# A change to a kernel

A Trainium2 kernel in raw Bass. Each change is traced through the code before it is run; then its result is given, and at the end why.

## The inputs

From the reference program:

~~~python
D_MODEL = 1024
BATCH = 1
SEQ = 256
DEPTH = 2
DEC_BATCH = 8
DEC_SEQ = 1
PAST_LEN = 1024
PAGE_SIZE = 128
HEAD_DIM = 64
D_MIX = D_MODEL
A_HEADS = 4
A_WIDTH = A_HEADS * HEAD_DIM
A_BRANCHES = ((128, 1), (512, 4), (2048, 16))
A_WIN = max(w for w, _ in A_BRANCHES)
B_HEADS = 8
B_KV_HEADS = 2
B_GROUP = B_HEADS // B_KV_HEADS
B_WIDTH = B_HEADS * HEAD_DIM
B_KV_WIDTH = B_KV_HEADS * HEAD_DIM
CMP_BLK = 32
SEL_BLK = 64
CMP_PER_SEL = SEL_BLK // CMP_BLK
N_SEL = 16
B_WIN = 512
FORCE_BONUS = 16.0
C_WIDTH = D_MIX - A_WIDTH - B_WIDTH
C_BLOCKS = 4
C_BLK = C_WIDTH // C_BLOCKS
CONV_W = 4
LRU_C = 8.0
D_FF = 2816
ALPHA = (2 * DEPTH) ** 0.25
BETA = (8 * DEPTH) ** -0.25
ROPE_THETA = 10000.0
Q_BLK = 128
EPS = 1e-5
SCALE = HEAD_DIM ** -0.5
IN_SPLITS = (A_WIDTH, A_WIDTH, A_WIDTH, B_WIDTH, B_KV_WIDTH, B_KV_WIDTH, B_KV_WIDTH, B_KV_WIDTH, B_KV_WIDTH, B_KV_WIDTH, 3 * B_HEADS, C_WIDTH, C_WIDTH)
IN_IS_VALUE = (0, 0, 1, 0, 0, 1, 0, 1, 0, 1, 0, 0, 0)
~~~

The reference program's inputs, by name, type and shape:

~~~text
x_prompt: float32 [1, 256, 1024]
x_sample: float32 [8, 1, 1024]
cache_a_kv: float32 [2, 8, 1024, 2, 4, 64]
cache_bc_kv: float32 [2, 80, 128, 2, 2, 64]
cache_bs_kv: float32 [2, 80, 128, 2, 2, 64]
cache_bw_kv: float32 [2, 8, 512, 2, 2, 64]
state_c_h: float32 [2, 8, 256]
state_c_conv: float32 [2, 8, 3, 256]
page_table: int32 [8, 8]
w_in: float32 [2, 1024, 2584]
b_gate: float32 [2, 24]
cmp_wk: float32 [2, 32, 64]
cmp_wv: float32 [2, 32, 64]
out_g_a: float32 [2, 256]
out_g_b: float32 [2, 512]
out_g_c: float32 [2, 256]
conv_w: float32 [2, 4, 256]
conv_b: float32 [2, 256]
lru_wr: float32 [2, 4, 64, 64]
lru_br: float32 [2, 256]
lru_wi: float32 [2, 4, 64, 64]
lru_bi: float32 [2, 256]
lru_lam: float32 [2, 256]
w_out: float32 [2, 1024, 1024]
ln_g: float32 [2, 3, 1024]
ln_b: float32 [2, 3, 1024]
ffn_wg: float32 [2, 2, 1024, 2816]
ffn_wu: float32 [2, 2, 1024, 2816]
ffn_wd: float32 [2, 2, 2816, 1024]
~~~

## The kernel

This version passes the check below. Parts that the changes do not touch are left out, as marked.

~~~python
from contextlib import ExitStack
import concourse.bass as bass
from concourse import mybir
P = 128
D_MODEL = 1024
SEQ = 256
DEPTH = 2
DEC = 8
PAST = 1024
PAGE = 128
PAGES = PAST // PAGE
HD = 64
D_FF = 2816
CMP = 32
C_WIDTH = 256
ALPHA = (2 * DEPTH) ** 0.25
EPS = 1e-5
# ... lines 18 to 24 stand in the diff
FC = D_FF // P
TT = SEQ // P
N_TOKEN_MAJOR = 2048
N_GATES = 24
C_COL = N_TOKEN_MAJOR + N_GATES
AQ, AK, AV, BQ, BC, BS, BW = 0, 256, 512, 768, 1280, 1536, 1792
SLOTS = 3
SLOT = 4096
GROUP = 256
FFN_GROUPS = D_FF // GROUP
FFN_USES = FFN_GROUPS + KC
MIX_USES = 5 + 2
LAYER_USES = 2 * FFN_USES + MIX_USES
assert LAYER_USES % SLOTS == 0
WIN_USE, WOUT_USE = FFN_USES, FFN_USES + 5
LOOPED = FFN_GROUPS // SLOTS
HALF = DEC // 2
RING = HALF
RING_W = PAGES * 256 + 4 * 256 + 2 * 512
RB, RA = HALF * 8, HALF * 4
N_SEL = PAST + 1
N_WIN = 512 + 1
N_A = 256 + 1
ALU = mybir.AluOpType
ACT = mybir.ActivationFunctionType
F32 = mybir.dt.float32
F32R = mybir.dt.float32r
I32 = mybir.dt.int32
# ... lines 53 to 72 left out
class Tally:
# ... lines 74 to 78 left out
    def now(self, sem):
        return self.n.get(sem, 0)
def build(nc, x_prompt, x_sample, cache_a_kv, cache_bc_kv, cache_bs_kv, cache_bw_kv, state_c_h, state_c_conv,
# ... lines 82 to 87 left out
    with ctx:
# ... lines 89 to 147 left out
        assert (WIN_USE + 4) % SLOTS == (WOUT_USE + 2) % SLOTS == SLOTS - 1
# ... lines 149 to 185 left out
        def half_of(k, half):
            down = (k % (WOUT_USE + 2)) >= FFN_GROUPS and not WIN_USE <= k < WOUT_USE
# ... lines 188 to 193 left out
        def high(k, half):
            place = 2 + (k - WIN_USE) % 2 if WIN_USE <= k < WOUT_USE else k % SLOTS
# ... lines 196 to 213 left out
        v_full, v_free = sem("v_full"), sem("v_free")
        a_full, a_free = sem("a_full"), sem("a_free")
        s_full, s_free = sem("s_full"), sem("s_free")
# ... lines 217 to 222 left out
        prod_ready, cmp_ready, masked, exps, probs_ready, pv_done = (
            sem("prod_ready"), sem("cmp_ready"), sem("masked"), sem("exps"), sem("probs_ready"), sem("pv_done"))
# ... lines 225 to 230 left out
        kt_used, scores_read = sem("kt_used"), sem("scores_read")
# ... lines 232 to 250 left out
        def used(l, k):
            if k < 0:
                l, k = l - 1, k + LAYER_USES
            if k == WIN_USE:
                return a_full, l * A_LAYER + 2
            if k <= WIN_USE + 4 and k > WIN_USE:
                return v_full, V_START + l * V_LAYER + (5, 8, 11, 15)[k - WIN_USE - 1]
            if k in (WOUT_USE, WOUT_USE + 1):
                return y_full, (3 * l + 1) * KC + 4 * (k - WOUT_USE + 1)
            j = k > WOUT_USE
            g = k - (WOUT_USE + 2) * j
            if g < FFN_GROUPS:
                return up_full, (2 * l + j) * FC + 2 * (g + 1)
            return y_full, (3 * l + 2 * j) * KC + g - FFN_GROUPS + 1
        block = ctx.enter_context(nc.Block())
        @block.sync
        def _(sp):
            bc_count, ring_count = [0], [0]
            sp.dma_start(pt_sb[:, :], page_table.rearrange("b p -> (b p)").unsqueeze(0)).then_inc(page_in, 16)
            sp.dma_start(stage[:, 0:TT, :], x_prompt[0].rearrange("(t p) d -> p t d", p=P)).then_inc(x_in, 16)
            sp.dma_start(stage[0:DEC, TT, :], x_sample.rearrange("b s d -> (b s) d")).then_inc(x_in, 16)
            sp.dma_start(consts[:, 0:2 * P], table[:, 0:2 * P]).then_inc(consts_in, 16)
            sp.wait_ge(page_in, 16)
            def load_slot(l, k, parts):
                if l * LAYER_USES + k >= SLOTS:
                    sp.wait_ge(*used(l, k - SLOTS))
                for dst, src in parts:
                    sp.dma_start(dst, src).then_inc(landed[k % SLOTS], 16)
# ... lines 279 to 282 left out
            def load_ring(l, b, parts=range(4)):
                s = b % RING
                for part in parts:
                    if part == 0:
                        ring_count[0] += 1
                        if ring_count[0] > RING:
                            sp.wait_ge(ring_used, ring_count[0] - RING)
                    if part < 2:
                        for p in range(part * 4, part * 4 + 4):
                            page = sp.value_load(pt_sb[0:1, b * PAGES + p:b * PAGES + p + 1], min_val=0, max_val=n_pool - 1)
                            sp.dma_start(ring[:, s, p * 256:(p + 1) * 256],
                                         cache_bs_kv[l, bass.ds(page, 1)].rearrange("o r a h d -> (o r) (a h d)"))\
                                .then_inc(ring_in[s], 16)
                    if part == 2:
                        sp.dma_start(ring[:, s, 2048:3072].rearrange("p (t n) -> p t n", t=4),
                                     cache_bw_kv[l, b].rearrange("(t p) a h d -> p t (a h d)", p=P)).then_inc(ring_in[s], 16)
                    if part == 3:
                        rows_a = cache_a_kv[l, b].rearrange("r a h d -> r (a h d)")
                        sp.dma_start(ring[:, s, 3072:3584], rows_a[PAST - P:PAST, :]).then_inc(ring_in[s], 16)
                        sp.dma_start(ring[0:96, s, 3584:4096],
                                     rows_a[512:896, :].rearrange("(p s) n -> p s n", s=4)[:, 0, :]).then_inc(ring_in[s], 16)
                        sp.dma_start(ring[96:P, s, 3584:4096],
                                     rows_a[0:512, :].rearrange("(p s) n -> p s n", s=16)[:, 0, :]).then_inc(ring_in[s], 16)
            def load_bc(l, b, part):
                n = bc_count[0]
                bc_count[0] += 1
                if n >= 2:
                    sp.wait_ge(bc_used, n - 1)
                for i in range(4):
                    p = part * 4 + i
                    page = sp.value_load(pt_sb[0:1, b * PAGES + p:b * PAGES + p + 1], min_val=0, max_val=n_pool - 1)
                    sp.dma_start(bc_pages[:, n % 2, i, :],
                                 cache_bc_kv[l, bass.ds(page, 1)].rearrange("o r a h d -> (o r) (a h d)"))\
                        .then_inc(bc_in[n % 2], 16)
            def ffn(l, j, base):
                for g in range(SLOTS):
                    load_slot(l, base + g, ffn_parts(l, j, base + g, slice(g * GROUP, (g + 1) * GROUP)))
                    if l + j + g == 0:
                        sp.dma_start(consts[:, 2 * P:], table[:, 2 * P:]).then_inc(table_in, 16)
                with sp.Fori(1, LOOPED) as i:
                    for s in range(SLOTS):
                        sp.wait_ge(up_full, (2 * l + j) * FC + 2 * (s - SLOTS + 1) + i * (2 * SLOTS))
                        for dst, src in ffn_parts(l, j, base + s, bass.ds(i * (SLOTS * GROUP) + s * GROUP, GROUP)):
                            sp.dma_start(dst, src).then_inc(landed[(base + s) % SLOTS], 16)
                for g in range(LOOPED * SLOTS, FFN_GROUPS):
                    load_slot(l, base + g, ffn_parts(l, j, base + g, slice(g * GROUP, (g + 1) * GROUP)))
                wd = ffn_wd[l, j].rearrange("(c p) d -> p c d", p=P)
                for g in range(KC):
                    k = base + FFN_GROUPS + g
                    dst = slot(k)[:, 0:FC * P].rearrange("p (c d) -> p c d", c=FC)
                    load_slot(l, k, [(dst[:, a:a + FC // 2, :], wd[:, a:a + FC // 2, g * P:(g + 1) * P])
                                     for a in (0, FC // 2)])
            for l in range(DEPTH):
                ffn(l, 0, 0)
                w = w_in[l].rearrange("(c p) n -> p c n", p=P)
                def load_w_in(g, *halves):
                    col = slice((g - 1) * 512, g * 512) if g else slice(C_COL, C_COL + 512)
                    dst = slot(WIN_USE + g).rearrange("p (c n) -> p c n", c=KC)
                    for half in halves:
                        load_slot(l, WIN_USE + g, [(dst[:, half * 4:half * 4 + 4, :], w[:, half * 4:half * 4 + 4, col])])
                def load_pages(a, b):
                    for m in range(a, b):
                        load_bc(l, m // 2, m % 2)
                        if m in (4, 5):
# ... lines 347 to 360 stand in the diff
                    sp.wait_ge(v_full, V_START + (l - 1) * V_LAYER + 24)
                sp.dma_start(gate_w[:, :, :], w[:, :, N_TOKEN_MAJOR:C_COL]).then_inc(gate_w_in, 16)
# ... lines 363 to 369 stand in the diff
                for g in range(2):
                    dst = slot(WOUT_USE + g).rearrange("p (c n) -> p c n", c=KC)
                    col = slice(g * 512, (g + 1) * 512)
                    rows_b = wo[256:768, col].rearrange("(k g d) n -> k d g n", k=2, g=4)
                    load_slot(l, WOUT_USE + g, [
                        (dst[:, 0:2, :], wo[0:256, col].rearrange("(c p) n -> p c n", p=P)),
                        (dst[0:HD, 2:6, :], rows_b[0]), (dst[HD:P, 2:6, :], rows_b[1]),
                        (dst[:, 6:8, :], wo[768:1024, col].rearrange("(c p) n -> p c n", p=P))])
                for b in range(HALF, DEC):
                    load_ring(l, b)
                sp.wait_ge(mix_ready, l + 1)
                ffn(l, 1, WOUT_USE + 2)
        @block.gpsimd
        def _(pool):
            pool.memset(lru_w[:, :, :], 0.0).then_inc(cleared, 1)
            pool.memset(warm[:, :], 1.0).then_inc(warm_ready, 1)
            seen = Tally()
            for l in range(DEPTH):
                r0, r1 = rows[:, 2 * l, :], rows[:, 2 * l + 1, :]
                for at_, src in ((0, ln_g[l].rearrange("i (c p) -> (i c) p", p=P)),
                                 (24, ln_b[l].rearrange("i (c p) -> (i c) p", p=P)),
                                 (48, out_g_a[l].rearrange("(c p) -> c p", p=P)),
                                 (54, out_g_c[l].rearrange("(c p) -> c p", p=P)),
                                 (56, conv_w[l].rearrange("j (c p) -> (j c) p", p=P)),
                                 (64, conv_b[l].rearrange("(c p) -> c p", p=P)),
                                 (66, lru_br[l].rearrange("(c p) -> c p", p=P)),
                                 (68, lru_bi[l].rearrange("(c p) -> c p", p=P)),
                                 (70, lru_lam[l].rearrange("(c p) -> c p", p=P))):
# ... lines 398 to 452 left out
        def _(pe):
            seen, made = Tally(), Tally()
            def bank_v():
                n = made.next("v tiles")
# ... lines 457 to 459 left out
            def bank_a():
                n = made.next(a_full)
# ... lines 462 to 464 left out
            def bank_s():
                n = made.next(s_full)
                if n > 3:
                    pe.wait_ge(s_free, n - 3)
# ... lines 469 to 488 left out
            def ffn(l, j, base):
                f = 2 * l + j
                pe.wait_ge(v_free, made.now("v tiles"))
# ... lines 492 to 547 left out
            def mix(l):
# ... lines 549 to 566 left out
                k = WIN_USE
# ... lines 568 to 577 left out
                for g in range(4):
                    k = WIN_USE + 1 + g
                    for t in range(3):
                        r, col, _ = rows_of(t)
                        out = bank_v()
                        for c in range(KC):
                            last = product(out[0:r, :], mix_x_high[:, c, col], mix_x_low[:, c, col],
                                           *parts_of(k, c, slice(0, 512)), c == 0, c == KC - 1)
                        last.then_inc(v_full, 1)
                        compress()
                    if g == 0:
                        pe.wait_ge(lru_w_in, 16 * 8 * (l + 1))
                        pe.wait_ge(xc_ready, l + 1)
                        for c in range(2):
                            for i in range(2):
                                out = bank_a()
                                mm(out[:, 0:TOK], lru_w[:, c * 2 + i, :], xc[:, c, :], start=True, stop=True)\
                                    .then_inc(a_full, 1)
                    if g == 2:
                        pe.wait_ge(finals_ready, l + 1)
                        out = bank_v()
                        nc.tensor.transpose(out[0:36, 0:P], finals[:, 0, :], ident)
                        nc.tensor.transpose(out[0:36, P:2 * P], finals[:, 1, :], ident).then_inc(v_full, 1)
                        compress()
                pe.wait_ge(tok_ready, 12 * (l + 1))
                for n, col_t in enumerate((AQ, AQ + P, AK, AK + P, BQ, BQ + P, BQ + 2 * P, BQ + 3 * P, BS, BW)):
                    out = bank_v() if n % 2 else bank_a()
                    for t in range(3):
                        r, col, src = rows_of(t)
                        last = nc.tensor.transpose(out[:, col], src[:, col_t:col_t + P], ident[0:r, 0:r])
# ... lines 608 to 619 stand in the diff
                    g = 0 if c < 2 else 1 if c < 6 else 2
                    mm(banks[4 + g][:, 0:TOK], mean_w, squares[:, c % 2, :], start=c in (0, 2, 6), stop=c in (1, 5, 7))\
                        .then_inc(rms_stat, 1)
                def project(g, out):
                    k = WOUT_USE + g // 4
                    if g % 4 == 0:
                        pe.wait_ge(landed[k % SLOTS], landed_value(l, k))
                    w = slot(k).rearrange("p (c n) -> p c n", c=KC)
                    for c in range(KC):
                        if g == 0:
                            pe.wait_ge(yn_ready, l * KC + c + 1)
                        last = mm(out, w[:, c, (g % 4) * P:(g % 4 + 1) * P], mixed[:, c, :], start=(c == 0), stop=(c == KC - 1))
                    return last
                residual(3 * l + 1, project)
            feats_tiles = [0, 0]
            opened = [None]
            def prompt_start(l):
                pe.wait_ge(a_free, feats_tiles[0])
                pe.wait_ge(v_free, feats_tiles[1])
                pe.wait_ge(prod_ready, l + 1)
                out = bank_v()
                for t in range(TT):
                    part(out[:, 4 * t:4 * t + 4], prod_c[:, t, 0:P], table_of("sel4"), start=(t == 0), stop=False)
                rep = table_of("selrep").rearrange("p (t n) -> p t n", t=TT)
                for t in range(TT):
                    last = part(out[0:HD, P:2 * P], rep[:, t, :], prod_c[:, t, P:2 * P], start=False, stop=(t == 1))
                last.then_inc(v_full, 1)
                pe.wait_ge(gate_w_in, 16 * (l + 1))
                pe.wait_ge(x_restored, l + 1)
                for t in range(3):
                    r, col, _ = rows_of(t)
                    out = bank_v()
                    for c in range(KC):
                        last = mm(out[0:r, 0:N_GATES], x[:, c, col], gate_w[:, c, :], start=(c == 0), stop=(c == KC - 1))
                    last.then_inc(v_full, 1)
                pe.wait_ge(cmp_out, l + 1)
                out = bank_v()
                for hf in range(2):
                    last = nc.tensor.transpose(out[:, hf * P:(hf + 1) * P], kcmp_rows[:, hf, :], ident)
# ... lines 659 to 665 stand in the diff
                    def scores(u):
                        out = bank_s()[:, :].rearrange("p (b n) -> p b n", b=2)
                        for i in range(2):
                            if u < 2:
                                a, q, key = u * HD, i, 2 + i
                            else:
                                a, q, key = ((u - 2) % 2) * HD, 4 + (u - 2) // 2, 8 + i
                            last = part(out[:, i, 0:nk], feats[a:a + HD, q, q_cols], feats[a:a + HD, key, 0:nk],
                                        start=(i == 0), stop=(i == 1))
                        last.then_inc(s_full, 1)
                    def turn(u):
                        pe.wait_ge(probs_ready, done + u + 1 + (2 * l + qb + 1))
                        out = bank_a()
                        for i in range(2):
                            for kt in range(qb + 1):
                                n = i * (qb + 1) + kt
                                last = nc.tensor.transpose(out[:, n * P:(n + 1) * P],
                                                           probs[:, (done + u) % 3, i, kt * P:(kt + 1) * P], ident)
                        last.then_inc(a_full, 1)
                        turned[u] = made.now(a_full)
                    turned = {}
                    def values(u):
                        pe.wait_ge(a_free, turned[u])
                        pt = probs_t[:, (done + u) % 2, :]
                        if u < 2:
                            if u == 0:
                                opened[0] = bank_v()
                            out = opened[0]
                            for i in range(2):
                                for kt in range(qb + 1):
                                    n = i * (qb + 1) + kt
                                    v = AV + (2 * i + u) * HD
                                    last = part(out[u * HD:(u + 1) * HD, i * P:(i + 1) * P], tokens[:, kt, v:v + HD],
                                                pt[:, n * P:(n + 1) * P], start=(i == 0 and kt == 0), stop=(kt == qb))
# ... lines 700 to 706 left out
                        for i, base in enumerate((BS, BW)):
                            for kt in range(qb + 1):
                                n = i * (qb + 1) + kt
                                v = base + P + kv * HD
                                last = part(out[kv * HD:(kv + 1) * HD, 0:P], tokens[:, kt, v:v + HD],
                                            pt[:, n * P:(n + 1) * P], start=False, stop=(i == 1 and kt == qb))
                        last.then_inc(pv_done, 1)
                    for k in range(0 if ua else 2):
                        out = bank_s()
                        for g in range(4):
                            last = part(out[:, g * 8:g * 8 + 8], feats[k * HD:(k + 1) * HD, 4 + g, q_cols],
                                        kcmp[k * HD:(k + 1) * HD, :], start=(g == 0), stop=(g == 3))
                        last.then_inc(s_full, 1)
                    scores(ua)
                    scores(ua + 1)
                    if ua == 0:
                        pe.wait_ge(probs_ready, done + 1 + (2 * l + qb))
                        out = bank_a()
                        nc.tensor.transpose(out[0:HD, 0:P], pc[:, :], ident).then_inc(a_full, 1)
                    for u in range(ua, ub):
                        if u + 2 < ub:
                            scores(u + 2)
                        turn(u)
                        if u > ua:
                            values(u - 1)
                    values(ub - 1)
            def sample_scores(l, hf):
# ... lines 734 to 741 stand in the diff
                def qa_(b, c):
                    return q_a[:, (b * 2 + c) * RA:(b * 2 + c + 1) * RA]
                out = bank_v()
                for b in range(HALF):
                    k0 = (hf * HALF + b) * CMP
                    part(out[0:RB, 0:CMP], qb_(b), kcmp_s[:, k0:k0 + CMP], start=(b == 0), stop=False)
                for b in range(HALF):
                    for i in range(2):
                        part(out[0:RB, CMP + i:CMP + 1 + i], qb_(b), feats[:, 8 + i, b0 + b:b0 + b + 1], start=False, stop=False)
                    for c in range(2):
                        last = part(out[0:RA, CMP + 2:CMP + 3], qa_(b, c), feats[:, 2 + c, b0 + b:b0 + b + 1],
                                    start=False, stop=False)
                last.then_inc(v_full, 1)
                out = bank_v()
                ex = table_of("expand", DEC).rearrange("p (h r) -> p h r", h=2)
                mm(out[0:RB, 0:N_GATES], ex[:, hf, :], gates[0:DEC, 2, :], start=True, stop=True).then_inc(v_full, 1)
                pending = []
                def multiply(b, i, m, tile):
                    pe.wait_ge(a_free if i % 2 else v_free, tile)
                    kt = key_t[:, m % 4, :]
                    if i < 3:
                        last = part(banks[5 + i][0:RB, :], qb_(b), kt, start=(b == 0), stop=(b == HALF - 1))
                    else:
                        for c in range(2):
                            last = part(banks[4][0:RA, 0:256], qa_(b, c), kt[:, c * 256:(c + 1) * 256],
                                        start=(b == 0 and c == 0), stop=(b == HALF - 1 and c == 1))
                    last.then_inc(kt_used, 1)
                for b in range(HALF):
                    s = b
                    pe.wait_ge(ring_in[s], 16 * 12 * (n + 1))
                    for i in range(4):
# ... lines 773 to 782 left out
                        pending.append((b, i, m, made.now(a_full if i % 2 else "v tiles")))
# ... lines 784 to 791 left out
            def sample_values(l, hf):
                n = 2 * l + hf
# ... lines 794 to 808 left out
                for b in range(HALF):
# ... lines 810 to 812 left out
                    part(out_b[0:8, cols], p_t[:, 480:512][:, rows8], vcmp_s[:, hf * P:(hf + 1) * P], start=False, stop=False)
# ... lines 814 to 848 left out
        def _(act):
            made = Tally()
            go = nc.scalar.activation
            act.wait_ge(warm_ready, 1)
            def bank_a():
                n = made.next(a_full)
                act.wait_ge(a_full, n)
                return banks[2 + (n - 1) % 2]
            def own():
                act.wait_ge(act_own, made.now(act_own))
            def mark(ins):
                made.next(act_own)
# ... lines 861 to 887 left out
            def ffn(l, j):
# ... lines 889 to 914 left out
                def ahead(g):
                    if g < KC - 1:
                        split_high(base + FFN_GROUPS + g + 1, landed_value(l, base + FFN_GROUPS + g + 1))
                    elif not j:
                        split_high(WIN_USE, landed_value(l, WIN_USE))
                    elif l < DEPTH - 1:
                        split_high(0, landed_value(l + 1, 0))
                square_chunks(3 * l + 2 * j, ahead)
            def mix(l):
                def split_w_in(g):
                    if g >= 2:
                        act.wait_ge(*used(l, WIN_USE + g - 2))
                    split_high(WIN_USE + g, landed_value(l, WIN_USE + g))
                split_w_in(1)
                for c in range(2):
                    ps = bank_a()
                    go(gelu[:, c, :], ps[:, 0:TOK], ACT.Gelu_apprx_tanh).then_inc(a_free, 1)
                split_w_in(2)
                for c in range(2):
                    for i, dst in enumerate((lru_r, lru_i)):
                        ps = bank_a()
                        go(dst[:, c, :], ps[:, 0:TOK], ACT.Sigmoid,
                           bias=params[:, l, 66 + 2 * i + c:67 + 2 * i + c]).then_inc(a_free, 1)
                act.wait_ge(a_free, made.now(a_full))
                for c in range(2):
                    go(lru_t[:, c, :], lru_r[:, c, :], ACT.Tanh, scale=decay[:, l, c:c + 1]).then_inc(gate_r, 1)
                for c in range(2):
                    go(rstd[:, c, :], lru_r[:, c, :], ACT.Exp, scale=decay[:, l, c:c + 1]).then_inc(gate_r, 1)
                split_w_in(3)
                act.wait_ge(lru_f, l + 1)
                for c in range(2):
                    go(lru_t[:, c, :], lru_t[:, c, :], ACT.Sqrt, scale=-1.0).then_inc(lru_s, 1)
                split_w_in(4)
                go(warm[:, :], warm[:, :], ACT.Sigmoid)
                for n in range(0, 10, 2):
                    if n == 2:
                        act.wait_ge(x_restored, l + 1)
                    ps = bank_a()
                    go(feats[:, n, :], ps[:, 0:TOK], ACT.Copy).then_inc(a_free, 1)
                act.wait_ge(gates_raw, l + 1)
# ... lines 955 to 965 stand in the diff
                    go(rstd[:, g, :], banks[4 + g][:, 0:TOK], ACT.Sqrt, bias=eps[:, :],
                       scale=D_MODEL / (512 if g == 1 else 256)).then_inc(rms_std, 1)
                act.wait_ge(eps_ready, 1)
                for c in range(KC):
                    if c >= 2:
                        act.wait_ge(rms_stat, l * KC + c - 1)
                    go(squares[:, c % 2, :], mixed[:, c, :], ACT.Square).then_inc(rms_sq, 1)
                    if c == 3:
                        std(0, 1)
                    if c == 7:
                        std(1, 5)
                std(2, 7)
                def ahead(g):
                    if g == 1:
                        act.wait_ge(ring_used, 2 * HALF * (l + 1))
                        split_high(WOUT_USE + 2, landed_value(l, WOUT_USE + 2))
                square_chunks(3 * l + 1, ahead)
            def prompt_block(l, qb, ua, ub):
                nk = (qb + 1) * P
                done = (2 * l + qb) * 10
                if ua == 0:
                    act.wait_ge(masked, done + (2 * l + qb) + 1)
                    go(pc[:, :], pc[:, :], ACT.Exp).then_inc(exps, 1)
                def exp_unit(u):
                    act.wait_ge(masked, done + (2 * l + qb) + 2 + u)
                    r = (done + u) % 3
                    for i in range(2):
                        last = go(probs[:, r, i, 0:nk], probs[:, r, i, 0:nk], ACT.Exp, scale=-1.0,
                                  bias=stat[:, (done + u) % 4, i:i + 1],
                                  accum_out=stat[:, (done + u) % 4, 2 + i:3 + i])
                    last.then_inc(exps, 1)
                def evac(u):
                    if done + u >= 2:
                        act.wait_ge(pv_done, done + u - 1)
                    ps = bank_a()
                    n = 2 * (qb + 1) * P
                    go(probs_t[:, (done + u) % 2, 0:n], ps[:, 0:n], ACT.Copy).then_inc(a_free, 1)
                exp_unit(ua)
                if ua == 0:
                    if qb or l:
                        act.wait_ge(pv_done, done)
                    ps = bank_a()
                    go(pc_t[0:HD, :], ps[0:HD, 0:P], ACT.Copy).then_inc(a_free, 1)
                for u in range(ua + 1, ub):
                    exp_unit(u)
                    evac(u - 1)
                evac(ub - 1)
            def sample_scores(l, hf):
                n = 2 * l + hf
# ... lines 1015 to 1034 left out
        def _(dve):
            made = Tally()
# ... lines 1037 to 1039 left out
            def bank_v(full=v_full, value=None):
                n = made.next("v tiles")
                dve.wait_ge(full, made.next(v_full) if value is None else value)
# ... lines 1043 to 1045 left out
            def v_read():
                dve.wait_ge(v_free, made.now("v tiles"))
            def step(ins):
                ins.then_inc(vec, 1)
                dve.wait_ge(vec, made.next(vec))
            def mark(ins):
                ins.then_inc(vec, 1)
                made.next(vec)
            def settle():
                dve.wait_ge(vec, made.now(vec))
# ... lines 1056 to 1128 left out
            def ffn(l, j):
# ... lines 1130 to 1164 left out
                def ahead(g):
                    if g < KC - 1:
                        split_low(l, base + FFN_GROUPS + g + 1)
                    elif not j:
                        split_low(l, WIN_USE)
                    elif l < DEPTH - 1:
                        split_low(l + 1, 0)
                residual(3 * l + 2 * j, 0.5 / ALPHA, ahead)
            def rope(ps, col, heads, dst, t, r):
# ... lines 1174 to 1178 left out
                hf = HD // 2
                tt(t1, src, cos.to_broadcast([r, heads, HD]), ALU.mult)
                tt(t2[:, :, 0:hf], src[:, :, hf:HD], sin[:, :, 0:hf].to_broadcast([r, heads, hf]), ALU.mult)
                step(tt(t2[:, :, hf:HD], src[:, :, 0:hf], sin[:, :, hf:HD].to_broadcast([r, heads, hf]), ALU.mult))
                return tt(dst, t1, t2, ALU.add)
            def mix(l):
# ... lines 1185 to 1195 left out
                split_low(l, WIN_USE + 1)
# ... lines 1197 to 1215 left out
                for g in range(4):
                    for t in range(3):
                        r, _, tok = rows_of(t)
                        if t and g < 3:
                            split_low(l, WIN_USE + 2 + g, (t - 1,))
# ... lines 1221 to 1226 left out
                        elif g == 1:
                            rope(ps, 256, 4, bq[:, :, 0, :], t, r)
                            last = copy(tok[:, AV:AV + 256], ps[0:r, 0:256])
                        elif g == 2:
# ... lines 1231 to 1250 left out
                        dve.sem_inc(lru_f, 1)
                    if g == 1:
                        dve.wait_ge(lru_s, 2 * (l + 1))
                        step(tt(ix, th, ix, ALU.mult))
                        hs = lru_r
                        for c in range(2):
                            mark(nc.vector.tensor_tensor_scan(hs[:, c, 0:SEQ], a[:, c, 0:SEQ], ix[:, c, 0:SEQ], 0.0, ALU.mult, ALU.add))
                        h0 = states[:, l, 48:64].rearrange("p (c b) -> p c b", c=2)
                        step(tt(hs[:, :, SEQ:TOK], a[:, :, SEQ:TOK], h0, ALU.mult))
                        step(tt(hs[:, :, SEQ:TOK], hs[:, :, SEQ:TOK], ix[:, :, SEQ:TOK], ALU.add))
                        for c in range(2):
                            copy(finals[:, c, 0:1], hs[:, c, SEQ - 1:SEQ])
                            copy(finals[:, c, 1:9], hs[:, c, SEQ:TOK])
                            copy(finals[:, c, 9:12], conv_x[:, c, SEQ:SEQ + 3])
                            mark(copy(finals[:, c, 12:36].rearrange("p (b j) -> p b j", b=DEC), conv_s[:, c, :, 1:4]))
                        settle()
                        dve.sem_inc(finals_ready, 1)
                        mark(tt(mixed[:, 6:8, :], hs, gelu, ALU.mult))
                    if g == 2:
                        weight()
                        ps = bank_v()
                        free_v(copy(finals_t[0:36, :], ps[0:36, 0:256]))
                        v_read()
                        dve.sem_inc(state_ready, 1)
                tt(x[:, :, :], mix_x_high[:, :, :].bitcast(F32), mix_x_low[:, :, :].bitcast(F32), ALU.add).then_inc(x_restored, 1)
                dve.wait_ge(x_restored, l + 1)
                for n in range(1, 10, 2):
# ... lines 1278 to 1289 stand in the diff
                for c in range(KC):
                    g = 0 if c < 2 else 1 if c < 6 else 2
                    if c in (0, 2, 6):
                        dve.wait_ge(rms_std, 3 * l + g + 1)
                        step(nc.vector.reciprocal(rstd[:, g, :], rstd[:, g, :]))
                    stt(mixed[:, c, :], mixed[:, c, :], par[:, 48 + c:49 + c], rstd[:, g, :], ALU.mult, ALU.mult)\
                        .then_inc(yn_ready, 1)
                dve.wait_ge(rows_stored, 16 * 8 * (l + 1))
                def ahead(g):
                    if g == 1:
                        split_low(l, WOUT_USE + 2)
                residual(3 * l + 1, 1.0 / ALPHA, ahead)
            n_s = [0]
            def bank_s():
                n_s[0] += 1
                dve.wait_ge(s_full, n_s[0])
                return banks[5 + (n_s[0] - 1) % 3]
            def prompt_start(l):
                settle()
                for t in range(TT):
                    mark(tt(prod_c[:, t, 0:256], tokens[:, t, BC:BC + 256], cmp_w[:, l, :], ALU.mult))
                settle()
                dve.sem_inc(prod_ready, 1)
                ps = bank_v()
                copy(kcmp[:, :], ps[:, 0:8])
                free_v(tt(vcmp[0:HD, :].rearrange("p (g n) -> p g n", g=4),
                          ps[0:HD, P:2 * P].unsqueeze(1).to_broadcast([HD, 4, P]),
                          table_of("maskv", HD).rearrange("p (g n) -> p g n", g=4), ALU.mult))
# ... lines 1318 to 1333 left out
            def prompt_block(l, qb, ua, ub):
                    nk = (qb + 1) * P
                    done = (2 * l + qb) * 10
                    p3 = pc[:, :].rearrange("p (h n) -> p h n", h=8)
                    vis_add = table_of("vis_add")[:, qb * 8:qb * 8 + 8].unsqueeze(1).to_broadcast([P, 8, 8])
                    vis = table_of("vis")[:, qb * 8:qb * 8 + 8].unsqueeze(1).to_broadcast([P, 8, 8])
                    mx, sm, gt = pc_stat[:, 0:8], pc_stat[:, 8:16], pc_stat[:, 16:24]
                    if ua == 0:
                        for k in range(2):
                            ps = bank_s()
                            stt(pc[:, :].rearrange("p (g k n) -> p g k n", g=4, k=2)[:, :, k, :],
                                ps[:, 0:32].rearrange("p (g n) -> p g n", g=4), SCALE, vis_add[:, 0:4, :],
                                ALU.mult, ALU.add).then_inc(s_free, 1)
                        dve.wait_ge(s_free, n_s[0])
                        step(reduce(mx, p3, AX_X, ALU.max))
                        tt(p3, p3, mx.unsqueeze(2).to_broadcast([P, 8, 8]), ALU.subtract).then_inc(masked, 1)
                    def mask_unit(u):
                        ps = bank_s()[:, :].rearrange("p (b n) -> p b n", b=2)[:, :, 0:nk]
                        m = table_of("mask_a" if u < 2 else "mask_c")[:, qb * SEQ:qb * SEQ + nk]
                        r = (done + u) % 3
                        for i in range(2):
                            ttr(probs[:, r, i, 0:nk], ps[:, i, :], m, -SCALE, -MASKED, ALU.add, ALU.min,
                                stat[:, (done + u) % 4, i:i + 1]).then_inc(masked if i else s_free, 1)
                    def norm_unit(u):
                        dve.wait_ge(exps, done + (2 * l + qb) + 2 + u)
                        st = stat[:, (done + u) % 4, :]
                        step(nc.vector.reciprocal(st[:, 4:6], st[:, 2:4]))
                        if u >= 2:
                            h = ((u - 2) % 2) * 4 + (u - 2) // 2
                            step(tt(st[:, 4:6], st[:, 4:6], gates[:, qb, 3 * h + 1:3 * h + 3], ALU.mult))
                        pr = probs[:, (done + u) % 3, :, 0:nk]
                        tt(pr, pr, st[:, 4:6].unsqueeze(2).to_broadcast([P, 2, nk]), ALU.mult).then_inc(probs_ready, 1)
                    def collect(u):
                        if u < 0 or u % 2 == 0:
                            return
                        c = 2 + (u - 2) // 2
                        ps = bank_v(pv_done, done + u + 1)
                        if u == 1:
                            free_v(copy(mixed[:, 0:2, qb * P:(qb + 1) * P], ps[:, 0:2 * P].rearrange("p (c q) -> p c q", c=2)))
                            return
                        free_v(copy(mixed[:, c, qb * P:(qb + 1) * P], ps[:, 0:P]))
                    mask_unit(ua)
                    dve.wait_ge(gates_ready, 3 * (l + 1))
                    if ua == 0:
                        dve.wait_ge(exps, done + (2 * l + qb) + 1)
                        step(tt(p3, p3, vis, ALU.mult))
                        step(reduce(sm, p3, AX_X, ALU.add))
                        step(ts(sm, sm, 1e-30, None, ALU.max))
                        step(nc.vector.reciprocal(sm, sm))
                        gate0 = gates[:, qb, :].rearrange("p (k g t) -> p g k t", k=2, g=4)[:, :, :, 0]
                        step(tt(gt.rearrange("p (g k) -> p g k", k=2), sm.rearrange("p (g k) -> p g k", k=2), gate0, ALU.mult))
                        tt(p3, p3, gt.unsqueeze(2).to_broadcast([P, 8, 8]), ALU.mult).then_inc(probs_ready, 1)
                    for u in range(ua + 1, ub):
                        mask_unit(u)
                        norm_unit(u - 1)
                        if u - 3 >= ua:
                            collect(u - 3)
                    norm_unit(ub - 1)
                    for u in range(ub - 3, ub):
                        collect(u)
            def sample_scores(l, hf):
                n = 2 * l + hf
                b0 = SEQ + hf * HALF
                if hf == 0:
                    step(nc.vector.memset(q_b, 0.0))
                    step(nc.vector.memset(q_a, 0.0))
                for k in range(2):
                    half = slice(k * HD, (k + 1) * HD)
                    mark(copy(q_b[half, :].rearrange("p (b k) -> p b k", k=40)[:, :, k:k + 8:2],
                              feats[half, 4:8, b0:b0 + HALF].rearrange("p g b -> p b g")))
                    mark(copy(q_a[half, :].rearrange("p (b c k) -> p b c k", c=2, k=18)[:, :, :, k],
                              feats[half, 0:2, b0:b0 + HALF].rearrange("p c b -> p b c")))
                settle()
                dve.sem_inc(q_ready, 1)
                st = s_stat[0:RB, :]
                ps = bank_v()
                mark(ts(s_cmp[0:RB, :], ps[0:RB, 0:CMP], -SCALE, None, ALU.mult))
                mark(ts(s_sel[0:RB, 1024:1025], ps[0:RB, CMP:CMP + 1], -SCALE, None, ALU.mult))
                mark(ts(s_win[0:RB, 512:513], ps[0:RB, CMP + 1:CMP + 2], -SCALE, None, ALU.mult))
                free_v(ts(s_a[0:RA, 256:257], ps[0:RA, CMP + 2:CMP + 3], -SCALE, -LOG_OWN, ALU.mult, ALU.add))
                v_read()
                reduce(st[:, 0:1], s_cmp[0:RB, :], AX_X, ALU.min).then_inc(s_masked, 1)
                ps = bank_v()
                free_v(tt(st[:, 16:40], ps[0:RB, 0:N_GATES], table_of("headmask", RB), ALU.mult))
                v_read()
                mark(reduce(st[:, 40:43], st[:, 16:40].rearrange("p (h t) -> p t h", t=3), AX_X, ALU.add))
                def keys(b):
                    for i in (0, 2):
                        m = (n * HALF + b) * 4 + i
                        if m >= 4:
# ... lines 1424 to 1458 left out
                dve.sem_inc(scores_read, 1)
# ... lines 1460 to 1464 left out
            def sample_values(l, hf):
                n = 2 * l + hf
                b0 = SEQ + hf * HALF
# ... lines 1468 to 1476 left out
                mine = table_of("own", RB)[:, hf * 8:hf * 8 + 8]
                mine_a = table_of("own_a", RA)[:, hf * 8:hf * 8 + 8]
# ... lines 1479 to 1525 left out
def shape_table():
# ... lines 1527 to 1532 left out
    for qb in range(2):
        q = (qb * P + p)[:, None]
        delta = q - key
        count = ((delta <= 128).astype(int) + (delta % 4 == 0) + (delta % 16 == 0)) * (delta >= 0)
        t["mask_a"][:, qb * SEQ:(qb + 1) * SEQ] = np.where(count > 0, np.log(np.maximum(count, 1)) / SCALE, MASKED)
        t["mask_c"][:, qb * SEQ:(qb + 1) * SEQ] = np.where(delta >= 0, 0.0, MASKED)
        vis = (np.arange(8) * CMP + CMP - 1)[None, :] <= q
        t["vis"][:, qb * 8:qb * 8 + 8] = vis
        t["vis_add"][:, qb * 8:qb * 8 + 8] = np.where(vis, 0.0, MASKED)
# ... lines 1542 to 1558 left out
    for hf in range(2):
        for b in range(DEC):
            t["expand"][b, hf * RB:(hf + 1) * RB] = (hf * HALF + r // 8) == b
            t["own"][:RB, hf * 8 + b] = (hf * HALF + r // 8) == b
            t["own_a"][:RA, hf * 8 + b] = (hf * HALF + np.arange(RA) // 4) == b
# ... lines 1564 to 1589 left out
~~~

## The check

Each version is built for the chip and then run in the instruction-level simulator with its race detector on. The run must end, and the outputs must be finite and agree with the reference within bounds. A version can fail by a data race, a semaphore race, a deadlock, NaN or inf, wrong values, a read of memory that it has not written, or a refusal by the build. The simulator fills memory that was never written with NaN and refuses most reads of bytes that still belong to an earlier tile.

## Change 1, to the kernel above

~~~diff
--- before.py
+++ after.py
@@ -18,7 +18,8 @@
 SCALE = HD ** -0.5
 LRU_C = 8.0
 MASKED = -1e30
-SPLIT = 6
+UNITS = 10
+SPLIT = 2
 LOG_OWN = 1.0986122886681098
 TOK = SEQ + DEC
 KC = D_MODEL // P
@@ -347,14 +348,8 @@
                             load_w_in(3, m - 4)
                         elif m in (8, 9):
                             load_w_in(4, m - 8)
-                        elif m in (2, 3, 6, 7):
-                            load_ring(l, 0, [m % 4 if m > 5 else m - 2])
-                        elif 10 <= m < 14:
-                            load_ring(l, 1, [m - 10])
-                        elif m >= 14:
-                            if m == 14:
-                                sp.wait_ge(*used(l, WIN_USE + 3))
-                            load_ring(l, 3, [m - 14])
+                        elif m >= 12:
+                            load_ring(l, 0, [m - 12])
                 load_pages(0, 2)
                 load_w_in(0, 0, 1)
                 if l:
@@ -363,7 +358,9 @@
                 load_w_in(1, 0, 1)
                 load_w_in(2, 0, 1)
                 load_pages(2, 2 * DEC)
-                load_ring(l, 3, [2, 3])
+                load_ring(l, 1)
+                sp.wait_ge(*used(l, WIN_USE + 3))
+                load_ring(l, 3)
                 sp.wait_ge(*used(l, WIN_USE + 4))
                 load_ring(l, 2)
                 wo = w_out[l]
@@ -608,12 +605,13 @@
                     last.then_inc(v_full if n % 2 else a_full, 1)
                 feats_tiles[:] = made.now(a_full), made.now("v tiles")
                 prompt_start(l)
+                prompt_block(l, 0, 0, UNITS)
                 sample_scores(l, 0)
-                prompt_block(l, 0, 0, 10)
+                prompt_block(l, 1, 0, SPLIT)
                 sample_values(l, 0)
-                prompt_block(l, 1, 0, SPLIT)
+                prompt_block(l, 1, SPLIT, UNITS - SPLIT)
                 sample_scores(l, 1)
-                prompt_block(l, 1, SPLIT, 10)
+                prompt_block(l, 1, UNITS - SPLIT, UNITS)
                 sample_values(l, 1)
                 for c in range(KC):
                     pe.wait_ge(rms_sq, l * KC + c + 1)
@@ -659,7 +657,8 @@
                 last.then_inc(v_full, 1)
                 pe.wait_ge(cmp_ready, l + 1)
             def prompt_block(l, qb, ua, ub):
-                    pe.wait_ge(scores_read, 2 * l + (2 if ua else 1))
+                    if qb:
+                        pe.wait_ge(scores_read, 2 * l + (2 if ua >= UNITS - SPLIT else 1))
                     q_cols = slice(qb * P, (qb + 1) * P)
                     nk = (qb + 1) * P
                     done = l * 2 * 10 + qb * 10
@@ -734,8 +733,7 @@
                 n = 2 * l + hf
                 pe.wait_ge(q_ready, n + 1)
                 pe.wait_ge(gates_ready, 3 * (l + 1))
-                if hf:
-                    pe.wait_ge(s_free, made.now(s_full))
+                pe.wait_ge(s_free, made.now(s_full))
                 b0 = SEQ + hf * HALF
                 def qb_(b):
                     return q_b[:, b * RB:(b + 1) * RB]
@@ -955,11 +953,12 @@
                 for t in range(3):
                     r, _, _ = rows_of(t)
                     go(gates[0:r, t, :], gates[0:r, t, :], ACT.Sigmoid).then_inc(gates_ready, 1)
+                prompt_block(l, 0, 0, UNITS)
                 sample_scores(l, 0)
-                prompt_block(l, 0, 0, 10)
                 prompt_block(l, 1, 0, SPLIT)
+                prompt_block(l, 1, SPLIT, UNITS - SPLIT)
                 sample_scores(l, 1)
-                prompt_block(l, 1, SPLIT, 10)
+                prompt_block(l, 1, UNITS - SPLIT, UNITS)
                 act.wait_ge(mix_ready, l + 1)
                 def std(g, last):
                     act.wait_ge(rms_stat, l * KC + last + 1)
@@ -1278,12 +1277,13 @@
                     ps = bank_v()
                     free_v(copy(feats[:, n, :], ps[:, 0:TOK]))
                 prompt_start(l)
+                prompt_block(l, 0, 0, UNITS)
                 sample_scores(l, 0)
-                prompt_block(l, 0, 0, 10)
+                prompt_block(l, 1, 0, SPLIT)
                 sample_values(l, 0)
-                prompt_block(l, 1, 0, SPLIT)
+                prompt_block(l, 1, SPLIT, UNITS - SPLIT)
                 sample_scores(l, 1)
-                prompt_block(l, 1, SPLIT, 10)
+                prompt_block(l, 1, UNITS - SPLIT, UNITS)
                 sample_values(l, 1)
                 v_read()
                 dve.sem_inc(mix_ready, 1)
~~~

### Trace

1. The hunks in order.
- Constants: `UNITS = 10` is added and `SPLIT` goes from 6 to 2.
- SP, `load_pages`: ring 0 loads only at m = 12..15. The interleaved loads of rings 1 and 3 go.
- SP, after `load_pages`: all of ring 1, a wait on `used(l, WIN_USE + 3)`, all of ring 3, then the old wait and ring 2.
- PE `mix`: block 0 before `sample_scores(l, 0)`; block 1 cut into units 0-1, 2-7 and 8-9 around `sample_values(l, 0)` and `sample_scores(l, 1)`.
- PE `prompt_block`: the `scores_read` wait only for qb = 1, with a new threshold (banks 5-7).
- PE `sample_scores`: the `s_free` wait for both halves.
- ACT and DVE `mix`: the same new order of calls.

2. SP ring loads. Can they block? In layer 0 `ring_count` runs 1..4 for rings 0, 1, 3, 2, and `if ring_count[0] > RING` is false for all four, so no `ring_used` wait arises. `load_ring(l, 0, [m - 12])` gives parts 0..3. Every ring still gets 8 + 1 + 3 = 12 DMAs, which matches `16 * 12 * (n + 1)`. In layer 1 the count starts at 9 and waits for `ring_used` 5..8, all produced by layer 0's second half, whose loads were issued at b = 4..7. Ring 3 still follows `used(l, WIN_USE + 3)` and ring 2 follows `used(l, WIN_USE + 4)`. These refer to `v_full` tiles of the w_in products, which precede any prompt block. No cycle shows.

3. Moving the calls shifts counts. Does any SP threshold on `v_full` or `a_full` move? The `used` thresholds (5, 8, 11, 15) and the 24 for `gate_w` count tiles made up to `prompt_start`, which is unmoved. The per-layer totals do not depend on the order of later calls. This closes.

4. Banks 5-7 are shared by `bank_s` and the sample scores. The sample scores of half 0 now follow block 0, and `pe.wait_ge(s_free, made.now(s_full))` holds them until every score tile is read. Block 1 with ua = 0 and ua = 2 waits `scores_read` 2l + 1; ua = 8 satisfies `ua >= UNITS - SPLIT` and waits 2l + 2. Block 0 of layer 1 has no wait of its own, but PE already passed 2l + 2 = 2 in layer 0's last block. DVE's `bank_s` has only the counter `n_s`, two k tiles plus ten units per block, and its order is the same as PE's. This closes.

5. PE in the new pieces. `range(0 if ua else 2)` gives the two compression tiles only at ua = 0, and both cuts are even. For (8, 10), PE runs `scores(8)`, `scores(9)`, `turn(8)`, `turn(9)`, `values(8)`, `values(9)`. The lines that open the tile for u ≥ 2 are left out. `collect` reads one tile per odd unit, so one v tile per pair is what the protocol requires. ACT runs `exp_unit(8)`, `exp_unit(9)`, `evac(8)`, `evac(9)`, which matches PE's two `turn` tiles.

6. DVE `collect` in each piece: is each odd unit collected exactly once? The loop collects u - 3 only `if u - 3 >= ua`. The tail is `for u in range(ub - 3, ub): collect(u)`, with no comparison against ua.
- Block 0, (0, 10): the loop gives 0..6, the tail 7, 8, 9. Once each.
- (0, 2): the loop has u = 1 only and collects nothing. The tail gives -1, 0, 1; -1 returns by `u < 0`, 0 returns as even, 1 is collected. Correct.
- (2, 8): the loop u = 3..7 collects 2, 3, 4; the tail gives 5, 6, 7. Unit 7 is collected here.
- (8, 10): the loop u = 9 has 6 >= 8 false. The tail gives 7, 8, 9. Unit 7 is odd and not negative, so it is collected a second time.
With the old cut, (6, 10) had the tail 7, 8, 9 and all were its own. Pieces of two units starting above 0 are new.

7. What the second `collect(7)` does in layer 0, with done = 10. It calls `bank_v(pv_done, 18)`, which takes `made.next("v tiles")`. Let N be the tile PE opens for units 8 and 9. DVE and PE agreed on the tally up to N - 1, so DVE's extra call receives number N, the tile of units 8 and 9. Its bank arithmetic is in left-out lines, but the number is the one with which the old final pair found its tile. The wait `pv_done >= 18` was already met by unit 7 (the eighth unit of the block). It says nothing of units 8 or 9, whose values are 19 and 20.
The copy then reads `ps[:, 0:P]` and rewrites `mixed[:, 4, 128:256]`, since c = 2 + 5 // 2 = 4.

8. Does anything else order this read against PE's writes to tile N? On the DVE side, the read follows `norm_unit(9)`, and only `pv_done` 18 is waited for. On the PE side, `turn(9)` waits for `norm_unit(9)` through `probs_ready`, and then `values(8)` waits `a_free` at `turned[8]`, raised by ACT's `evac(8)`. Neither chain includes the duplicate copy, which comes after `norm_unit(9)` in the DVE stream. A slot reuse wait on `v_free` concerns tiles before N; the copy's own increment is the N-th. So PE's matmuls of `values(8)` write the first P columns of that bank while DVE may read them, and neither waits for the other. The Trainium skill's PSUM page says that two engines on one bank and quadrant at once raise a collision and that the hardware does not arbitrate. This is a data race that no schedule orders.

9. What follows. `free_v` on the duplicate raises `v_free` one too many, and `collect(9)` takes number N + 1, so it looks beyond the bank of units 8 and 9 although its `pv_done` wait of 20 is right. `mixed[:, 5, 128:256]` then gets another tile's content, and `mixed[:, 4, 128:256]` is overwritten too. `sample_values(l, 1)` and the following phases carry DVE's tally one ahead of PE's. DVE would also declare a tile free before reading it, so further races and wrong values come behind. The extra increment only raises `v_free`, so PE's reuse waits pass earlier rather than later. A hang does not come first.

10. Remaining places. `q_ready` and `gates_ready` are produced by DVE and ACT in the same call order in which PE waits for them. In `sample_scores(l, 0)` on DVE, `q_b` and `q_a` read `feats`, which the prompt block does not write. The inner lines of `sample_values` and of ACT's `sample_scores` are left out and cannot be judged. No new operand shape or allocation appears, so a build refusal has no cause in the printed lines.

11. Weighing. The SP reordering and the score-bank waits close. The certain fault is the tail of `collect` in (8, 10): unit 7 is taken twice, and the copy reads PE's open tile N with a wait that was already satisfied. It is met in layer 0, and the missing order exists on every schedule. The wrong contents of `mixed` are real but come after the race. The forecast is a data race on the PSUM bank of units 8 and 9.

Verdict before the run: it fails with a data race (chance of passing: 3 in 100).

### Result

The version failed with a data race.

~~~text
PsumBankConflict: PSUM bank conflict (core 0): PE WRITE(bank1) and the earlier DVE READ(bank1) both use PSUM bank 1, partitions 0-31, and nothing orders them: the earlier instruction is DVE instruction #618 and engine PE is only synchronized with DVE instructions through #617.
Prior Instruction I-15980 : DVE TensorCopy wait:S[pv_done]>=18 out=[dt.float32@shared_set+7920:[[12560, 128], [1, 128]]] in=[dt.float32@bank1_set:[[512, 128], [1, 128]]]  update:S[v_free]++1
Current Instruction I-7334 :  PE Matmult wait:S[v_free]>=70 out=[dt.float32@bank1_set:[[512, 128], [1, 128]]] in=[dt.float32@mean_sb_set:[[264, 64], [1, 128]], dt.float32@shared_set+9232:[[12560, 64], [1, 128]]] start_tensor_calc=True stop_tensor_calc=False tile_size=(64, 128) tile_position=(0, 0) 
~~~

## Trying a fix

Steps 6 to 8 found this: DVE's `TensorCopy` with `pv_done` >= 18 is the second `collect(7)`, reading bank1; PE's `Matmult`, waiting `v_free` >= 70, likely opens the tile of units 8 and 9. `collect` must reject units below its piece's `ua`; one guard covers loop and tail.

~~~diff
--- before.py
+++ after.py
@@ -1365,5 +1365,5 @@
                         tt(pr, pr, st[:, 4:6].unsqueeze(2).to_broadcast([P, 2, nk]), ALU.mult).then_inc(probs_ready, 1)
                     def collect(u):
-                        if u < 0 or u % 2 == 0:
+                        if u < ua or u % 2 == 0:
                             return
                         c = 2 + (u - 2) // 2
~~~

The pieces of block 1 now collect unit 1, units 3, 5, 7, and unit 9; block 0 still collects all five odd units. DVE takes one tile per pair, as PE opens them, so unit 9 waits for `pv_done` 20 on its own bank and `v_free` gains no extra count. At (0, 2) the guard still rejects -1. The remaining risk is a second fault in the left-out sample lines, which the new call order could expose. Chance of passing: 88 in 100.

The patched version passed the check.

The run confirms the cause in the simulator; the patched version was not run on a chip. The guard cures the fault: the duplicate copy, its tally step and its `v_free` increment are gone. No wait is added, and the new order of calls stays whole. The tail's `range` could have started at the larger of `ua` and `ub - 3` instead. That the matmul opens the tile of units 8 and 9 remains a guess at left-out lines.

## Why change 1 failed

The rule comes from the message and the PSUM page: two engines on one bank and quadrant must be ordered. By that page, accesses that overlap on a chip raise a collision error with no arbitration, and the colliding reads mostly return wrong data. No chip run is shown here.

Before the change the cut (6, 10) protected these lines: its piece had four units, so a tail of three could not reach below its start.

The trace in hindsight. The forecast was right. Step 6 decided it by listing the tail of each piece, and step 7 derived the wait that the message prints. Step 4 gives the wrong reason for closing: the count of `s_free` does not show that every score tile is read, because `.then_inc(masked if i else s_free, 1)` raises it after the first half of a unit's tile. The second half is covered because `turn` waits `probs_ready`, which DVE raises in `norm_unit` after that read.

The second fault of step 9, `collect(9)` looking at tile N + 1 and the tally staying one ahead, is gone from the patched version, because the extra `bank_v` call is gone. Its pass also shows that the simulator finds no fault in the left-out lines that steps 5 and 10 could not judge.

To carry over. When a software-pipelined loop is cut into pieces, list the units that each piece drains and check that every unit is drained exactly once. A fixed look-back that reaches below a piece's start must be cut short or guarded where the previous piece has already drained that unit. Here a piece of two units with a drain of three repeats a unit of the previous piece.
